# A change to a kernel

A Trainium2 kernel in Tile. Each change is traced through the code before it is run; then its result is given, and at the end why.

## The inputs

From the reference program:

~~~python
D_MODEL = 1024
BATCH = 1
SEQ = 1024
DEPTH = 1
DEC_BATCH = 8
DEC_SEQ = 8
PAST_LEN = 8192
PAGE_SIZE = 128
D_MIX = D_MODEL
D_A = D_MIX // 2
D_B = D_MIX - D_A
HEAD_A = 128
H_A = D_A // HEAD_A
DK = HEAD_A
DV = HEAD_A
HEAD_B = 128
H_B = D_B // HEAD_B
CHUNK_A = 64
CHUNK_B = 128
D_IN = 4 * D_A + 3 * D_B
EPS = 1e-6
kernel_name = "hymba_hgrn2_chunkmlp_step"
_first_inputs = setup_inputs
_narrow_inputs = setup_inputs
_drawn_inputs = setup_inputs
def setup_inputs(seed: int = 0) -> dict:
    key = jax.random.key(seed)
    ks = jax.random.split(key, 14)
    f32 = jnp.float32
    x_prompt = jax.random.normal(ks[0], (BATCH, SEQ, D_MODEL), f32)
    x_sample = jax.random.normal(ks[1], (DEC_BATCH, DEC_SEQ, D_MODEL), f32)
    state_hgrn = 0.3 * jax.random.normal(ks[2], (DEPTH, DEC_BATCH, H_A, DK, DV), f32)
    norm_g = 1.0 + 0.02 * jax.random.normal(ks[3], (DEPTH, D_MODEL), f32)
    w_in = jax.random.normal(ks[4], (DEPTH, D_MODEL, D_IN), f32) * D_MODEL ** -0.5
    lb_logits = 0.5 * jax.random.normal(ks[5], (DEPTH + 1, D_A), f32)
    hgrn_norm_g = 1.0 + 0.02 * jax.random.normal(ks[6], (DEPTH, D_A), f32)
    sgu_ln_g = 1.0 + 0.02 * jax.random.normal(ks[7], (DEPTH, D_B), f32)
    sgu_ln_b = 0.02 * jax.random.normal(ks[8], (DEPTH, D_B), f32)
    w_s = jax.random.normal(ks[9], (DEPTH, H_B, CHUNK_B, CHUNK_B), f32) * CHUNK_B ** -0.5
    b_s = 1.0 + 0.1 * jax.random.normal(ks[10], (DEPTH, H_B, CHUNK_B), f32)
    w_out = jax.random.normal(ks[11], (DEPTH, D_MIX, D_MODEL), f32) * D_MIX ** -0.5
    final_norm_g = 1.0 + 0.02 * jax.random.normal(ks[12], (D_MODEL,), f32)
    return {"x_prompt": x_prompt, "x_sample": x_sample, "state_hgrn": state_hgrn,
            "norm_g": norm_g, "w_in": w_in, "lb_logits": lb_logits,
            "hgrn_norm_g": hgrn_norm_g, "sgu_ln_g": sgu_ln_g, "sgu_ln_b": sgu_ln_b,
            "w_s": w_s, "b_s": b_s, "w_out": w_out, "final_norm_g": final_norm_g}
def setup_inputs(seed=0):
    import zlib
    import numpy as np
    out = dict(_first_inputs(seed))
    spreads = {}
    factors = {}
    for name, (base, spread) in spreads.items():
        noise = np.random.default_rng([zlib.crc32(name.encode()), seed]).standard_normal(out[name].shape)
        drawn = base * np.exp(spread * noise) if base else spread * noise
        out[name] = __import__('jax').numpy.asarray(drawn.astype(out[name].dtype))
    for name, factor in factors.items():
        out[name] = (out[name] * factor).astype(out[name].dtype)
    return out
def setup_inputs(seed=0):
    out = dict(_narrow_inputs(seed))
    wider = {'hgrn_norm_g': 8.4, 'sgu_ln_g': 3.18, 'sgu_ln_b': 3.33, 'final_norm_g': 3.25}
    for name, times in wider.items():
        mean = out[name].mean()
        out[name] = (mean + times * (out[name] - mean)).astype(out[name].dtype)
    return out
def setup_inputs(seed=0):
    import zlib
    import numpy as np
    out = dict(_drawn_inputs(seed))
    spreads = {}
    factors = {}
    for name, (base, spread) in spreads.items():
        noise = np.random.default_rng([zlib.crc32(name.encode()), seed]).standard_normal(out[name].shape)
        drawn = base * np.exp(spread * noise) if base else spread * noise
        out[name] = __import__('jax').numpy.asarray(drawn.astype(out[name].dtype))
    for name, factor in factors.items():
        out[name] = (out[name] * factor).astype(out[name].dtype)
    return out
~~~

## The kernel

This version passes the check below. Parts that the changes do not touch are left out, as marked.

~~~python
from collections import deque
from contextlib import ExitStack
import numpy as np
import concourse.bass as bass
import concourse.tile as tile
from concourse import mybir
from concourse._compat import with_exitstack
F32 = mybir.dt.float32
F32R = mybir.dt.float32r
AF = mybir.ActivationFunctionType
ALU = mybir.AluOpType
AX = mybir.AxisListType
PSUM = bass.MemoryType.PSUM
P = 128
D = 1024
KD = 8
SEQ = 1024
NB = 8
NS = 64
T = SEQ + NS
NH = 4
NT = 9
EPS = 1e-6
HALVES = (slice(0, 512), slice(512, 1024))
SPLIT = 4
GELU_C = 0.044715
GELU_S = 2.0 * 0.7978845608028654 * GELU_C
GROUPS = ((0, 384, 3), (384, 768, 3), (768, 1088, 2))
Q_COL, F_COL, I_COL, ZA_COL, U_COL, V_COL, ZB_COL = (512 * j for j in range(7))
def build_consts():
    parts, cols, at = [], {}, 0
    def put(name, a):
        nonlocal at
        full = np.zeros((P, a.shape[1]), np.float32)
        full[: a.shape[0]] = a
        parts.append(full)
        cols[name] = (at, at + a.shape[1])
        at += a.shape[1]
    s = np.arange(P)[:, None]
    sl = s % 32
    def versions(block, sub, t):
        n = block // sub
        out = []
        for b in range(32 // block):
            for gap in range(1, n):
                for j in range(gap, n):
                    for r in range(sub):
                        out.append((b * block + j * sub + r, b * n + j - gap))
        return out
    def level(block, sub):
        ls = versions(block, sub, None)
        return np.concatenate([(sl // sub == blk) for _, blk in ls], axis=1)
    put("ident", np.eye(P))
    diag = (sl == np.arange(32)[None, :])
    m1 = []
    for gap in (1, 2, 3):
        for b in range(8):
            for r in range(gap, 4):
                m1.append(sl == 4 * b + r - gap)
    m1 = np.concatenate([diag] + m1, axis=1)
    half = np.concatenate([(sl < 16)] * 16, axis=1)
    put("mask", np.concatenate([m1, level(16, 4), half], axis=1))
    m4 = np.concatenate([(sl // 4 == 2 * b) for b in range(4) for _ in range(4)], axis=1)
    put("mask_s", np.concatenate([m1, m4], axis=1))
    put("blk", (s // 32 == np.arange(P)[None, :] // 32))
    put("tril", (np.arange(P)[None, :] <= s))
    put("seq", (s // 8 == np.arange(8)[None, :]))
    put("seq2", (s % 64 // 8 == np.arange(8)[None, :]))
    put("four", np.broadcast_to((np.arange(P)[None, :] // 32 == np.arange(P)[None, :] % 32 // 8), (P, P)))
    put("rep", (np.arange(64)[None, :] % 8 == s)[:8])
    return np.concatenate(parts, axis=1), cols
CONSTS, CCOL = build_consts()
@with_exitstack
def trunk(ctx, tc, x_prompt, x_sample, state, norm_g, w_in, lb_logits, hgrn_g, ln_g, ln_b, w_s, b_s, w_out,
          final_g, consts, y_prompt, y_sample, st_prompt, st_sample, vc_prompt, vc_sample):
    nc = tc.nc
    V, S, G, PE = nc.vector, nc.scalar, nc.gpsimd, nc.tensor
    GATE, BLK, LOW = V, G, V
    mmul = PE.matmul
    xp = x_prompt[0]
    xs = x_sample.rearrange("b t d -> (b t) d")
    yp = y_prompt[0]
    ys = y_sample.rearrange("b t d -> (b t) d")
    win = w_in[0]
    wout = w_out[0]
    tiles = [(i * P, P) for i in range(8)] + [(SEQ, NS)]
    ctx.enter_context(tc.manual_schedule(engines={mybir.EngineType.PE}))
    keep = ctx.enter_context(tc.tile_pool(name="keep", bufs=1))
    wst = ctx.enter_context(tc.tile_pool(name="wst", bufs=2))
    hpool = tc.alloc_tile_pool(name="hpool", bufs=1, side="right")
    we = tc.alloc_tile_pool(name="we", bufs=3, side="right")
    psm = ctx.enter_context(tc.tile_pool(name="psm", bufs=3, space=PSUM))
    pss = ctx.enter_context(tc.tile_pool(name="pss", bufs=1, space=PSUM))
    psx = ctx.enter_context(tc.tile_pool(name="psx", bufs=3, space=PSUM))
    def bank(pool, name):
        return pool.tile([P, 512], F32, tag=pool.name, name=name)
    def mult(o, a, b, eng=V):
        eng.tensor_tensor(o, a, b, op=ALU.mult)
    idt = keep.tile([P, P], F32, name="idt")
    cst = keep.tile([P, CONSTS.shape[1] - P], F32, name="cst")
    def const(name):
        a, b = CCOL[name]
        return cst[:, a - P:b - P]
    half_c = keep.tile([P, 8], F32, name="half_c")
    euler = keep.tile([P, 8], F32, name="euler")
    vm = keep.tile([P, 8, 9 * P], F32, name="vm")
    vis = keep.tile([P, 512], F32, name="vis")
    hT = hpool.tile([P, 2, KD, T], F32R, name="hT")
    col12 = keep.tile([P, 12], F32, name="col12")
    lb = keep.tile([P, NH], F32, name="lb")
    lb1 = keep.tile([P, NH], F32, name="lb1")
    qs = keep.tile([P, 8, 80], F32, name="qs")
    fs = keep.tile([P, NH, NS], F32, name="fs")
    ks = keep.tile([P, NH, NS], F32, name="ks")
    zs = keep.tile([P, NH, NS], F32, name="zs")
    wtm = tc.alloc_tile_pool(name="wtm", bufs=8, reuse_waits="tile")
    px = tc.alloc_tile_pool(name="px", bufs=1, reuse_waits="tile")
    hs = wtm.tile([P, KD, 2, NS], F32R, tag="hs", bufs=1, name="hs")
    xts = {}
    def load_x(i):
        t0, n = tiles[i]
        xt = px.tile([P, D], F32, tag="xt", bufs=3, name=f"xt{i}")
        x = xp[t0:t0 + n] if i < 8 else xs
        for c in (HALVES if i == 0 else (slice(0, D),)):
            nc.sync.dma_start(xt[:n, c], x[:, c])
        xts[i] = xt
    def rsqrt_mean(out, ss, n_cols, count, rows=P):
        G.tensor_scalar(out, ss, 1.0 / count, EPS, op0=ALU.mult, op1=ALU.add)
        G.tensor_tensor(out, out, half_c[:rows, :n_cols], op=ALU.pow)
    load_x(0)
    gB = px.tile([P, D], F32, name="gB")
    nc.sync.dma_start(gB, norm_g[0].partition_broadcast(P))
    nc.sync.dma_start(idt, consts[:, 0:P])
    warm = px.tile([P, 512], F32, tag="fb", name="warm")[:, :P]
    V.memset(warm, 0.0)
# ... lines 136 to 139 left out
    def warm_up(times):
        for _ in range(times):
            mmul(wps[:, :P], lhsT=warm, rhs=warm, start=True, stop=True)
    warm_up(12)
    def square_x(i):
        n = tiles[i][1]
        xt = xts[i]
        xn = px.tile([P, D], F32, tag="xn", bufs=2, name=f"xn{i}")
        ss = px.tile([P, 2], F32, tag="ss", bufs=2, name=f"ss{i}")
        if i == 0:
            for b, c in enumerate(HALVES):
                S.activation(xn[:, c], xt[:, c], AF.Square, accum_out=ss[:, b:b + 1])
            V.tensor_scalar(ss[:, 0:1], ss[:, 0:1], D * EPS, None, op0=ALU.add)
            V.tensor_scalar(ss[:, 0:1], ss[:, 0:1], ss[:, 1:2], 1.0 / D, op0=ALU.add, op1=ALU.mult)
            G.tensor_tensor(ss[:, 0:1], ss[:, 0:1], half_c[:, 0:1], op=ALU.pow)
        else:
            S.activation(xn[:n], xt[:n], AF.Square, accum_out=ss[:n, 0:1])
            rsqrt_mean(ss[:n, 0:1], ss[:n, 0:1], 1, D, n)
        xts[i] = (xt, xn, ss)
    def scale_x(i, b):
        n = tiles[i][1]
        xt, xn, ss = xts[i]
        c = slice(512 * b, 512 * b + 512)
        V.scalar_tensor_tensor(xn[:n, c], xt[:n, c], ss[:n, 0:1], gB[:n, c], op0=ALU.mult, op1=ALU.mult)
    turned_x = {}
    def turn_x(i, b):
        n = tiles[i][1]
        xn = xts[i][1]
        ps = bank(psx, f"xps{i}_{b}")
        pv = ps.rearrange("p (k t) -> p k t", k=4)
        for k in range(4):
            PE.transpose(pv[:, k, :n], xn[:n, (4 * b + k) * P:(4 * b + k + 1) * P], idt[:n, :n])
        turned_x[i, b] = pv[:, :, :n]
    def high_x(i, b):
        t0, n = tiles[i]
        S.activation(hT[:, 0, 4 * b:4 * b + 4, t0:t0 + n], turned_x[i, b], AF.Copy)
    def low_x(i, b):
        t0, n = tiles[i]
        hi, lo = (hT[:, j, 4 * b:4 * b + 4, t0:t0 + n] for j in range(2))
        V.tensor_tensor(lo, turned_x.pop((i, b)), hi.bitcast(F32), op=ALU.subtract)
        if i == 8:
            S.activation(hs[:, 4 * b:4 * b + 4, 0], hi.bitcast(F32), AF.Copy)
            S.activation(hs[:, 4 * b:4 * b + 4, 1], lo.bitcast(F32), AF.Copy)
    def norm_x(i):
        square_x(i)
        for b in range(2):
            scale_x(i, b)
    def rows_x(i):
        for b in range(2):
            turn_x(i, b)
            high_x(i, b)
            low_x(i, b)
    wparts = {}
    def load_wtm(col, k, stage):
        st = stage[0].tile([P, 512], F32, tag=stage[1], name=f"wst{col}_{k}")
        nc.sync.dma_start(st, win[k * P:(k + 1) * P, col:col + 512])
        hi = wtm.tile([P, 512], F32R, tag="wth", name=f"wth{col}_{k}")
        lo = wtm.tile([P, 512], F32R, tag="wtl", name=f"wtl{col}_{k}")
        wparts[col, k] = (hi, lo, st)
    def high_wtm(col, k):
        hi, lo, st = wparts[col, k]
        S.activation(hi, st, AF.Copy)
    def low_wtm(col, k, eng):
        hi, lo, st = wparts[col, k]
        eng.tensor_tensor(lo, st, hi.bitcast(F32), op=ALU.subtract)
        wparts[col, k] = (hi, lo)
    def tm_part(ps, col, i, ks):
        t0, n = tiles[i]
        for k in ks:
            wh, wl = wparts[col, k]
            h, l = (hT[:, j, k, t0:t0 + n] for j in range(2))
            if i < 8:
                pairs = ((h, wh), (l, wh), (h, wl))
            else:
                pairs = ((hs[:, k].rearrange("p j t -> p (j t)"), wh), (h, wl))
            for p, (a, w) in enumerate(pairs):
                m = P if p == 0 else n
                mmul(ps[:m], lhsT=a, rhs=w, start=(k == 0 and p == 0), stop=(k == 7 and p == len(pairs) - 1),
                     skip_group_check=i == 8)
    def tm_group(col, i):
        ps = bank(psm, f"tm{col}_{i}")
        tm_part(ps, col, i, range(KD))
        return ps
    def folded(pool, ps, name, tags):
        a = pool.tile([P, 512], F32, tag=tags[0], bufs=tags[1], name=f"{name}a")
        b = pool.tile([P, 512], F32, tag=tags[2], bufs=tags[3], name=f"{name}b")
        S.activation(a, ps, AF.Copy)
        nc.sync.dma_start(b[:NS], a[NS:])
        nc.sync.dma_start(b[NS:], a[:NS])
        return a, b
    def evac_i(i, ps):
        if i < 8:
            S.activation(vm[:, 0:4, i * P:i * P + P], ps.rearrange("p (h e) -> p h e", h=NH), AF.Copy)
        else:
            a, b = folded(px, ps, "ifold", ("fa", 1, "fb", 1))
            V.tensor_tensor(vis, a, b, op=ALU.add)
    stages = [(we, "weh")] * 3 + [(we, "wel")] * 3 + [(wst, "wst")] * 2
    seq = [0, 1, 2, 3, 8, 4, 5, 6, 7]
    for k in range(KD):
        load_wtm(I_COL, k, stages[k])
        if k == 3:
            load_x(1)
    load_x(2)
    nc.sync.dma_start(cst, consts[:, P:])
    ps0 = bank(psm, "tmi0")
    with tc.manual_schedule(engines={mybir.EngineType.DVE, mybir.EngineType.Activation}):
# ... lines 246 to 278 left out
        low_x(1, 1)
        tm_part(ps0, I_COL, 0, range(5, KD))
    evac_i(0, ps0)
    norm_x(2)
    load_x(3)
    for a in range(1, NT):
# ... lines 285 to 290 left out
        if a + 1 < NT:
            rows_x(seq[a + 1])
        tm_part(ps, I_COL, seq[a], range(4, KD))
        evac_i(seq[a], ps)
    for k in range(KD):
        load_wtm(V_COL, k, stages[k])
        high_wtm(V_COL, k)
        low_wtm(V_COL, k, G if k in (3, 6) else V)
    px.release()
    pv_ = tc.alloc_tile_pool(name="pv", bufs=1, reuse_waits="tile")
    bsB = pv_.tile([P, NH, P], F32, name="bsB")
    lnB = [pv_.tile([P, 512], F32, name=f"lnB{j}") for j in range(2)]
    WT = pv_.tile([P, NH, P], F32, name="WT")
    WTs = pv_.tile([NS, NH, NB, 8], F32, name="WTs")
    rows = pv_.tile([12, P], F32, name="rows12")
    ws = pv_.tile([P, NH, P], F32, tag="va", bufs=2, name="ws")
# ... lines 307 to 312 left out
    def small_setup_1():
# ... lines 314 to 317 left out
        m = pv_.tile([P, NH], F32, name="lbm")
        e = pv_.tile([P, 2, NH], F32, name="lbe")
        V.tensor_tensor(m, l0, l1, op=ALU.max)
        V.tensor_tensor(e[:, 0], l0, m, op=ALU.subtract)
        V.tensor_tensor(e[:, 1], l1, m, op=ALU.subtract)
        ef = e.rearrange("p a b -> p (a b)")
        G.tensor_tensor(ef, euler, ef, op=ALU.pow)
# ... lines 325 to 329 left out
    def small_setup_2():
        ps = bank(psx, "psw")
        pv = ps.rearrange("p (h t) -> p h t", h=NH)
        for h in range(NH):
            PE.transpose(pv[:, h], ws[:, h], idt)
        S.activation(WT, pv, AF.Copy)
    def small_setup_3():
        ps = bank(psx, "psws")
        pv = ps[:NS, :32].rearrange("p (h t) -> p h t", h=NH)
        w8 = pv_.tile([8, NH, 8], F32, name="w8")
        V.tensor_copy(w8, WT[0:8, :, 0:8])
        mmul(ps[:NS, :32], lhsT=const("rep")[:8], rhs=w8.rearrange("p h t -> p (h t)"), start=True, stop=True)
        for h in range(NH):
            mult(WTs[:, h], pv[:, h].unsqueeze(1).to_broadcast([NS, NB, 8]),
                 const("seq")[:NS].unsqueeze(2).to_broadcast([NS, NB, 8]))
    vns = {}
    def evac_v(i, ps):
        n = tiles[i][1]
        if i == 8:
            fa, fb = folded(pv_, ps, "vfold", ("fa", 1, "fb", 1))
            src = fb[:n]
            V.tensor_tensor(src, fa[:n], fb[:n], op=ALU.add)
        else:
            src = ps[:n]
        a = pv_.tile([P, 512], F32, tag="va", bufs=2, name=f"va{i}")[:n]
        vn = pv_.tile([P, 512], F32, tag="vg", bufs=4, name=f"vg{i}")[:n]
        S.activation(a, src, AF.Square)
        V.scalar_tensor_tensor(a, a, 1.0 / GELU_C, src, op0=ALU.add, op1=ALU.mult)
        S.activation(a, a, AF.Sigmoid, scale=GELU_S)
        mult(vn, a, src)
        st = pv_.tile([P, 6], F32, tag="bst", bufs=2, name=f"bst{i}")[:n]
        mv = pv_.tile([P, 2], F32, tag="bmv", bufs=2, name=f"bmv{i}")[:n]
        rs = pv_.tile([P, 1], F32, tag="brs", bufs=2, name=f"brs{i}")[:n]
        V.bn_stats(st, vn)
        V.bn_aggr(mv, st)
        rsqrt_mean(rs, mv[:, 1:2], 1, 1.0, n)
        V.tensor_scalar(vn, vn, mv[:, 0:1], rs, op0=ALU.subtract, op1=ALU.mult)
        mult(vn, vn, lnB[0][:n])
        V.tensor_tensor(vn, vn, lnB[1][:n], op=ALU.add)
        if i == 7:
            nc.sync.dma_start(vc_prompt.rearrange("a b t h e -> (a b t) (h e)"), vn)
        if i == 8:
            nc.sync.dma_start(vc_sample.rearrange("a b t h e -> (a b t) (h e)"), vn)
        vns[i] = vn
    def mix(i):
# ... lines 375 to 378 left out
        for h in range(NH):
            rhs = WT[:, h] if i < 8 else WTs[:, h].rearrange("p b t -> p (b t)")
            mmul(pv[:, h], lhsT=vn[:, h * P:(h + 1) * P], rhs=rhs, start=True, stop=True)
        if i < 8:
            V.tensor_tensor(vm[:, 4:8, t0:t0 + n], pv, bsB, op=ALU.add)
        else:
            for h in range(NH):
                V.tensor_tensor(vm[:, 4 + h, t0:t0 + n].rearrange("p (b t) -> p b t", b=NB),
                                pv[:, h].rearrange("p (b t) -> p b t", b=NB),
                                bsB[:, h, 0:8].unsqueeze(1).to_broadcast([P, NB, 8]), op=ALU.add)
    order = []
    for h in range(NH):
        order += [(kind, h, g) for g in range(3) for kind in ("f", "q")]
        order += [(kind, h, g) for kind in ("u", "zb") for g in range(3)]
    order += [("za", h, g) for h in range(NH) for g in range(3)]
    col_of = {"f": F_COL, "q": Q_COL, "u": U_COL, "zb": ZB_COL, "za": ZA_COL}
    e_tiles = list(dict.fromkeys((kind, h) for kind, h, _ in order))
    wes = {}
    def load_we():
        if not e_tiles:
            return []
        kind, h = e_tiles.pop(0)
        col = col_of[kind] + P * h
        hi = we.tile([P, KD, P], F32R, tag="weh", name=f"weh{kind}{h}")
        lo = we.tile([P, KD, P], F32R, tag="wel", name=f"wel{kind}{h}")
        wes[kind, h] = (hi, lo)
        halves = []
        for b in range(2):
            st = wst.tile([P, 4, P], F32, tag="wst", name=f"wes{kind}{h}_{b}")
            nc.sync.dma_start(st, win[b * 512:(b + 1) * 512, col:col + P].rearrange("(k p) e -> p k e", p=P))
            halves.append((hi[:, 4 * b:4 * b + 4], lo[:, 4 * b:4 * b + 4], st))
        return halves
    def split_we(hi, lo, st, eng=G):
        S.activation(hi, st, AF.Copy)
        yield
        eng.tensor_tensor(lo, st, hi.bitcast(F32), op=ALU.subtract)
        yield
    def et_part(ps, kind, h, g, ks):
        a, b, _ = GROUPS[g]
        hi, lo = wes[kind, h]
        for k in ks:
            for p, (wt, j) in enumerate(((hi, 0), (hi, 1), (lo, 0))):
                mmul(ps[:, :b - a], lhsT=wt[:, k], rhs=hT[:, j, k, a:b], start=(k == 0 and p == 0), stop=(k == 7 and p == 2))
    def et_group(kind, h, g):
        ps = bank(psm, f"{kind}{h}_{g}")
        et_part(ps, kind, h, g, range(KD))
        return ps
# ... lines 426 to 445 left out
    pw = ctx.enter_context(tc.tile_pool(name="pw", bufs=1, reuse_waits="tile"))
    pe = ctx.enter_context(tc.tile_pool(name="pe", bufs=1, reuse_waits="tile"))
    ph = tc.alloc_tile_pool(name="ph", bufs=1, reuse_waits="tile")
    def sigmoid(ps, scale=1.0, src=None):
        n = ps.shape[1]
        sg = pe.tile([P, 384], F32, tag="sg", bufs=3, name="sg")[:, :n]
        S.activation(sg, ps if src is None else src, AF.Sigmoid, scale=scale)
        return sg
    units = {}
    born = deque()
    def evac_f(h, g, ps):
# ... lines 457 to 459 left out
        fk = ph.tile([P, 2, 384], F32, tag="fk", bufs=3, name=f"fk{h}_{g}")
# ... lines 461 to 465 left out
        S.activation(k, f, AF.Copy, bias=1.0, scale=-1.0)
# ... lines 467 to 470 left out
    def evac_q(h, g, ps):
# ... lines 472 to 474 left out
        qv = ph.tile([P, 12, 80], F32, tag="qv1", bufs=3, name=f"qv1_{h}_{g}")
# ... lines 476 to 485 left out
    def evac_u(h, g, ps):
        a, b, _ = GROUPS[g]
        ps = ps[:, :b - a]
        x2 = pe.tile([P, 384], F32, tag="sg", bufs=3, name="x2")[:, :b - a]
# ... lines 490 to 502 left out
    def evac_zb(h, g, ps):
        a, b, _ = GROUPS[g]
        ps = ps[:, :b - a]
        sg = sigmoid(ps)
        yield
        mult(sg, sg, ps)
        yield
        m = vm[:, 4 + h, a:b]
        mult(m, m, sg, GATE)
        yield
# ... lines 513 to 532 left out
    def level1(q1, f, k, k4, nblk):
        f4 = f.rearrange("p (b r) -> p b r", r=4)
        n4 = f4.shape[1]
        p2 = ph.tile([P, 192], F32, tag="p2", name="p2")[:, :2 * n4].rearrange("p (b r) -> p b r", r=2)
        a4 = ph.tile([P, 96], F32, tag="a4", name="a4")[:, :n4]
# ... lines 538 to 566 left out
    def level1_scores(d, pv, nc2):
        bc = lambda a, b, r: umask[:, a:b].rearrange("p (b r) -> p b r", r=r).unsqueeze(1).to_broadcast(
            [P, nc2, (b - a) // r, r])
        mult(d, pv[:, :, 0:32], mask[:, 0:32].unsqueeze(1).to_broadcast([P, nc2, 32]))
        yield
        d4 = d.rearrange("p c (b r) -> p c b r", r=4)
        for a, b, r in ((32, 56, 3), (56, 72, 2), (72, 80, 1)):
            V.copy_predicated(d4[:, :, :, 4 - r:4], bc(a, b, r), pv[:, :, a:b].rearrange("p c (b r) -> p c b r", r=r))
            yield
    states, plan = {}, {}
    class Unit:
        def __init__(self, h, g, qv, f, k):
            self.h, self.g, self.qv, self.f, self.k = h, g, qv, f, k
            self.t0, _, self.nch = GROUPS[g]
            self.n = 128 * self.nch
            self.c0 = self.t0 // P
            s = 3 * NH * h + 4 * g + 6
            self.window = (s - 4, s)
            self.todo, self.per = self.factors(), ((8, 4), (8, 4), (8, 4), (8, 4))
            for lag, stage in enumerate((self.scores, self.keys, self.updates, self.outputs, None, self.turn)):
                if stage:
                    plan.setdefault(s + lag, []).append(stage)
        def new(self, tag, cols, bufs=1):
            return ph.tile([P, cols], F32, tag=tag, bufs=bufs, name=f"{tag}_{self.h}_{self.g}")
        def factors(self):
# ... lines 592 to 660 left out
            seg = lambda o: q32[:, :, o:o + 32]
            ab = lambda j: a[:, :, j:j + 1].to_broadcast([P, nch, 32])
            a64 = new("a64", 6)[:, :2 * nch].rearrange("p (c j) -> p c j", j=2)
            a96 = new("a96", 3)[:, :nch]
# ... lines 665 to 693 left out
        def scores(self):
            n, nch = self.n, self.nch
            q4, q16, q32 = self.q4, self.q16, self.q32
            ps = pss.tile([P, 1024], F32, tag="pss", name=f"sc{self.h}_{self.g}")
            pv = ps[:, :256 * nch].rearrange("p (c x) -> p c x", c=nch)
            for c in range(nch):
                o = lambda j, lo, hi: pv[32 * j:32 * j + 32, c, lo:hi]
                w = lambda k, j: k[:, 128 * c + 32 * j:128 * c + 32 * j + 32]
                for j in range(4):
                    mmul(o(j, 0, 80), lhsT=w(self.k, j), rhs=self.qv[:, 4 * c + j], start=True, stop=True)
# ... lines 704 to 707 left out
                for j in range(4):
                    t = 128 * c + 32 * j
                    mmul(o(j, 128, 144), lhsT=w(self.k16, j), rhs=q16[:, t + 16:t + 32], start=True, stop=True)
                for j, (lo, hi) in enumerate(((32, 128), (128, 192), (192, 224))):
                    mmul(o(j, 144 + 32 * j, 240), lhsT=w(self.k32, j), rhs=q32[:, c, lo:hi], start=True, stop=True)
            yield
            self.st = self.new("ring", 512, 4)[:, :n].rearrange("p (c j t) -> p c j t", c=nch, j=4)
            self.pv = pv
            d = ph.tile([P, 3, 32], F32, tag="d", bufs=2, name=f"d{self.h}_{self.g}")[:, :nch]
# ... lines 717 to 726 left out
            yield
            mult(self.st, d.unsqueeze(2).to_broadcast([P, nch, 4, 32]), blk.unsqueeze(1).to_broadcast([P, nch, 4, 32]), BLK)
            yield
        def keys(self):
# ... lines 731 to 737 left out
            yield
            sf = self.st.rearrange("p c j t -> p c (j t)")
            for j in range(3):
                S.activation(sf[32 * j:32 * j + 32, :, 32 * j + 32:], self.pv[32 * j:32 * j + 32, :, 144 + 32 * j:240], AF.Copy)
                yield
        def updates(self):
            h, g, nch = self.h, self.g, self.nch
            ps = bank(psx, f"u{h}_{g}")
            for c in range(nch):
                mmul(ps[:, c * P:c * P + P], lhsT=self.kt[:, c * P:c * P + P], rhs=vm[:, h, (self.c0 + c) * P:(self.c0 + c + 1) * P],
                     start=True, stop=True)
            yield
            sn = ph.tile([P, 3, P], F32, tag="S", bufs=2, name=f"S{h}_{g}")
            prev = states.get(h)
            self.s_in = [prev]
            for c in range(nch):
                u = ps[:, c * P:c * P + P]
                if prev is None:
                    V.tensor_copy(sn[:, c], u)
                else:
                    V.scalar_tensor_tensor(sn[:, c], prev, self.a128[:, c:c + 1], u, op0=ALU.mult, op1=ALU.add)
                prev = sn[:, c]
                self.s_in.append(prev)
                yield
            states[h] = prev
            if g == 2:
                nc.sync.dma_start(st_prompt[0, 0, h], prev)
        def outputs(self):
            h, g, n, nch = self.h, self.g, self.n, self.nch
            ps = bank(psx, f"o{h}_{g}")
            for c in range(nch):
                o = ps[:, c * P:c * P + P]
                s0 = self.s_in[c]
                mmul(o, lhsT=self.st[:, c].rearrange("p j t -> p (j t)"), rhs=vm[:, h, (self.c0 + c) * P:(self.c0 + c + 1) * P],
                     start=True, stop=s0 is None)
                if s0 is not None:
                    mmul(o, lhsT=self.q128[:, c * P:c * P + P], rhs=s0, start=False, stop=True)
            yield
# ... lines 776 to 787 left out
        def turn(self):
            h, n = self.h, self.n
            ps = bank(psx, f"ot{h}_{self.g}")
            for c in range(self.nch):
                PE.transpose(ps[:, c * P:c * P + P], self.on[:, c * P:c * P + P], idt)
            yield
            S.activation(vm[:, h, self.t0:self.t0 + n], ps[:, :n], AF.Copy, scale=col12[:, 8 + h:9 + h])
            yield
    class Sample:
        def __init__(self):
            s = 3 * NH * (NH - 1) + 4 * 2 + 6 + 3
            self.window = (s - 3, s)
            self.todo, self.per = self.factors(), ((8, 4), (8, 4), (8, 4))
            plan.setdefault(s, []).append(self.scores)
            for j in range(6):
                plan.setdefault(s + 1 + j, []).append(lambda j=j: self.step(j))
        def new(self, tag, cols, bufs=1, dtype=F32):
            return ph.tile([P, cols], dtype, tag=tag, bufs=bufs, name=f"s_{tag}")
        def factors(self):
# ... lines 807 to 838 left out
            S.activation(vh, vis, AF.Copy)
            V.tensor_tensor(vh[NS:], vis[NS:], vh[NS:].bitcast(F32), op=ALU.subtract)
            yield
            self.vh = vh
            yield from self.queries(0)
            yield from self.values(0)
        def scores(self):
            both = pss.tile([P, 1024], F32, tag="pss", name="s_sc")
            pv = both[:, :192].rearrange("p (c x) -> p c x", c=2)
            self.po = both[:, 512:]
            for p in range(2):
                w = lambda k, j: k[:, 128 * p + 32 * j:128 * p + 32 * j + 32]
                for j in range(4):
                    mmul(pv[32 * j:32 * j + 32, p, 0:80], lhsT=w(self.k, j), rhs=qs[:, 4 * p + j], start=True, stop=True)
# ... lines 853 to 860 left out
            d = ph.tile([P, 3, 32], F32, tag="d", bufs=2, name="s_d")[:, :2]
# ... lines 862 to 865 left out
            yield
            self.st = self.new("k128", 384)[:, :256].rearrange("p (c j t) -> p c j t", c=2, j=4)
            mult(self.st, d.unsqueeze(2).to_broadcast([P, 2, 4, 32]), blk.unsqueeze(1).to_broadcast([P, 2, 4, 32]), BLK)
            yield
            kh = self.new("on", 512, dtype=F32R)
            kl = self.new("kt", 512, dtype=F32R)
            S.activation(kh, ps, AF.Copy)
            V.tensor_tensor(kl[:NS], ps[:NS], kh[:NS].bitcast(F32), op=ALU.subtract)
            G.memset(kl[NS:].bitcast(F32), 0.0)
            yield
            self.kh, self.kl = kh, kl
        def load(self, p):
            for hh in range(2):
                for x in range(2):
                    tag, bufs, n = ("qv1", 3, 960) if hh == 0 else ("ring", 4, 512)
                    s0 = ph.tile([P, n], F32, tag=tag, bufs=bufs, name=f"s0_{p}{hh}{x}")[:, :512].rearrange(
                        "p (b v) -> p b v", b=4)
                    nc.sync.dma_start(s0, state[0, 4 * x:4 * x + 4, 2 * p + hh].rearrange("b k v -> k b v"))
                    self.s0[2 * p + hh, x] = s0
        def queries(self, p):
            qm = ph.tile([P, 672], F32, tag="qv32", name=f"qm_{p}")[:, :512].rearrange("p (j b t) -> p j b t", j=4, b=4)
            four = const("four").rearrange("p (b t) -> p b t", b=4)
            for j in range(4):
                mult(qm[:, j], self.q8[:, 128 * p + 32 * j:128 * p + 32 * j + 32].unsqueeze(1).to_broadcast([P, 4, 32]), four, BLK)
                yield
            self.qm[p] = qm
        def values(self, h):
            for x in range(2):
                vb = ph.tile([P, 4, P], F32R, tag="fk", bufs=3, name=f"vb_{h}_{x}")
                mult(vb, self.vh[:, h * P:h * P + P].bitcast(F32).unsqueeze(1).to_broadcast([P, 4, P]),
                     const("seq2")[:, 4 * x:4 * x + 4].unsqueeze(2).to_broadcast([P, 4, P]))
                self.vb[h, x] = vb
                yield
        def step(self, j):
# ... lines 900 to 902 left out
            if j in (1, 2, 3, 4):
                after.append(self.state(j - 1))
                next(after[-1])
            if j == 5:
                after.append(self.turn())
                next(after[-1])
            yield
            if j == 4:
                after.append(self.outputs())
            for a in after:
                yield from a
# ... lines 914 to 918 left out
        def rows(self, p):
            po, qm = self.po[:, p * P:p * P + P], self.qm[p]
            for j in range(4):
                h = 2 * p + j // 2
                mmul(po[32 * j:32 * j + 32], lhsT=self.st[:, p, j], rhs=vis[:, h * P:h * P + P], start=True, stop=False)
            for b in range(4):
                for j in range(4):
                    mmul(po[32 * j:32 * j + 32], lhsT=qm[:, j, b], rhs=self.s0[2 * p + j // 2, j % 2][:, b], start=False,
                         stop=b == 3)
        def state(self, h):
            pus = []
            for x in range(2):
# ... lines 931 to 933 left out
                mmul(pu, lhsT=self.kl[:, h * P:h * P + P], rhs=vf, start=False, stop=True)
                pus.append(pu)
            yield
            for x, pu in enumerate(pus):
                four = slice(4 * x, 4 * x + 4)
                s0 = self.s0[h, x]
                for b in range(4):
                    V.scalar_tensor_tensor(s0[:, b], s0[:, b], self.a8[:, NB * h + 4 * x + b:NB * h + 4 * x + b + 1],
                                           pu[:, b * P:b * P + P], op0=ALU.mult, op1=ALU.add)
                    yield
                nc.sync.dma_start(st_sample[0, four, h].rearrange("b k v -> k b v"), s0)
        def outputs(self):
            on = self.new("k32", 256)
            ss = self.new("oss", 3, 2)[:, :2]
            for p in range(2):
                S.activation(on[:, p * P:p * P + P], self.po[:, p * P:p * P + P], AF.Square, accum_out=ss[:, p:p + 1])
            rsqrt_mean(ss, ss, 2, P)
            yield
            for p in range(2):
                S.activation(on[:, p * P:p * P + P], self.po[:, p * P:p * P + P], AF.Copy, scale=ss[:, p:p + 1])
            self.on = on
            yield
        def turn(self):
            ps = bank(psx, "s_ot")
            for p in range(2):
                PE.transpose(ps[:, p * P:p * P + P], self.on[:, p * P:p * P + P], idt)
            yield
            for h in range(NH):
                o, g = ps[:, h * NS:h * NS + NS], col12[:, 8 + h:9 + h]
                turned[h] = True
                if h in gated:
                    V.scalar_tensor_tensor(vm[:, h, SEQ:T], o, g, zs[:, h], op0=ALU.mult, op1=ALU.mult)
                else:
                    V.tensor_scalar(vm[:, h, SEQ:T], o, g, None, op0=ALU.mult)
                yield
    wo = {}
    def load_wo(pool, k, stage, lo_eng):
        hi = pool.tile([P, D], F32R, name=f"woh{k}")
        lo = pool.tile([P, D], F32R, name=f"wol{k}")
        for b in range(2):
            c = slice(512 * b, 512 * b + 512)
            st = stage[0].tile([P, 512], F32, tag=stage[1], bufs=stage[2], name=f"wos{k}_{b}")
            nc.sync.dma_start(st, wout[k * P:(k + 1) * P, c])
            S.activation(hi[:, c], st, AF.Copy)
            lo_eng.tensor_tensor(lo[:, c], st, hi[:, c].bitcast(F32), op=ALU.subtract)
        wo[k] = (hi, lo)
    def round_robin(threads):
        threads = [t for t in threads if t is not None]
        while threads:
            for t in list(threads):
                try:
                    next(t)
                except StopIteration:
                    threads.remove(t)
    FACTORS, FACTORS_S = 45, 36
    def share(unit, n):
        for _ in range(n):
            try:
                next(unit.todo)
            except StopIteration:
                unit.todo = None
                return
            yield
    def quota(m, part):
        while born and (m >= born[0].window[1] or born[0].todo is None):
            assert born[0].todo is None
            born.popleft()
        if not born or m < born[0].window[0]:
            return None
        unit = born[0]
        if part == 1 and m == unit.window[1] - 1:
            return share(unit, 999)
        return share(unit, unit.per[m - unit.window[0]][part])
    splits = deque()
    groups = list(first)
    B = {mybir.EngineType.DVE, mybir.EngineType.Activation, mybir.EngineType.Pool}
    with tc.manual_schedule(engines=B):
        for m in range(len(order) + 1):
            stages = [stage() for stage in plan.get(m, ())]
            if 3 <= m < len(order):
                kind, h, g = order[m]
                ps = bank(psm, f"{kind}{h}_{g}")
                groups.append(ps)
                et_part(ps, kind, h, g, range(SPLIT))
            for stage in stages:
                next(stage)
            if 3 <= m < len(order):
                et_part(ps, kind, h, g, range(SPLIT, KD))
            if m < len(order) and order[m][2] == 2:
                splits.extend(load_we())
            ready = []
            if m:
                kind, h, g = order[m - 1]
                ready.append(evac[kind](h, g, groups[m - 1]))
                next(ready[0])
            round_robin(ready + [quota(m, 0)])
            round_robin(stages + [quota(m, 1)] + ([split_we(*splits.popleft(), LOW)] if splits else []))
            if m == 49:
                load_wo(pw, 4, (wst, "wst", 2), V)
    while born:
        assert born.popleft().todo is None
    assert not splits and max(plan) <= len(order)
    ph.release()
    pc1 = ctx.enter_context(tc.tile_pool(name="pc1", bufs=1, reuse_waits="tile"))
    for k in (5, 6, 7):
        load_wo(pc1, k, (pc1, "wos", 6), V)
    split = {}
    def split_m(i):
        t0, n = tiles[i]
        t = pc1.tile([P, 2, 8, P], F32R, tag="mhl", bufs=2, name=f"mhl{i}")
        if i < 8:
            hi, lo = t[:, 0], t[:, 1]
        else:
            t = t.rearrange("p j k t -> p (j k t)")[:, :1024].rearrange("p (k j t) -> p k j t", j=2, t=NS)
            hi, lo = t[:, :, 0], t[:, :, 1]
        S.activation(hi, vm[:, :, t0:t0 + n], AF.Copy)
        V.tensor_tensor(lo, vm[:, :, t0:t0 + n], hi.bitcast(F32), op=ALU.subtract)
        split[i] = t
    we.release()
    hpool.release()
    pc = tc.alloc_tile_pool(name="pc", bufs=1, side="right", reuse_waits="tile")
    cseq = [0, 1, 2, 3, 8, 4, 5, 6, 7]
    xrs = {}
    def load_r(i):
        t0, n = tiles[i]
        xr = pc.tile([P, D], F32, tag="xr", bufs=2, name=f"xr{i}")
        nc.sync.dma_start(xr[:n], xp[t0:t0 + n] if i < 8 else xs)
        xrs[i] = xr
    split_m(0)
    split_m(1)
    for k in range(4):
        load_wo(pc, k, (pc1, "wos", 6), V)
    load_r(0)
    fgB = pc.tile([P, D], F32, name="fgB")
    nc.sync.dma_start(fgB, final_g.partition_broadcast(P))
    load_r(1)
    korder = [4, 5, 6, 7, 0, 1, 2, 3]
    def out_part(ps, i, c, ks):
        n = tiles[i][1]
        mt = split[i]
        for k in ks:
            wh, wl = wo[k]
            if i < 8:
                pairs = ((mt[:, 0, k], wh), (mt[:, 1, k], wh), (mt[:, 0, k], wl))
            else:
                pairs = ((mt[:, k].rearrange("p j t -> p (j t)"), wh), (mt[:, k, 0], wl))
            for p, (a, w) in enumerate(pairs):
                mm = P if p == 0 or i < 8 else n
                mmul(ps[:mm, :c.stop - c.start], lhsT=a, rhs=w[:, c], start=(k == korder[0] and p == 0),
                     stop=(k == korder[-1] and p == len(pairs) - 1), skip_group_check=i == 8)
    def finish(i, parts):
        t0, n = tiles[i]
        xr = xrs.pop(i)
        r = pc.tile([P, D], F32, tag="r", bufs=2, name=f"r{i}")
        junk = pc.tile([P, 512], F32, tag="junk", bufs=2, name=f"junk{i}")
        ss = pc.tile([P, 4], F32, tag="fss", bufs=2, name=f"fss{i}")
        for j, (ps, c) in enumerate(parts):
            w = c.stop - c.start
            V.tensor_tensor(r[:n, c], ps[:n, :w], xr[:n, c], op=ALU.add)
            if i == 8:
                fa = pc.tile([P, 512], F32, tag="junk", bufs=2, name=f"cfa{j}")
                S.activation(fa[NS:, :w], ps[NS:, :w], AF.Copy)
                nc.sync.dma_start(fa[:NS, :w], fa[NS:, :w])
                V.tensor_tensor(r[:n, c], r[:n, c], fa[:n, :w], op=ALU.add)
            S.activation(junk[:n, :w], r[:n, c], AF.Square, accum_out=ss[:n, j:j + 1])
            if j + 1 < len(parts):
                if j:
                    V.tensor_tensor(ss[:n, 0:1], ss[:n, 0:1], ss[:n, j:j + 1], op=ALU.add)
                else:
                    V.tensor_scalar(ss[:n, 0:1], ss[:n, 0:1], D * EPS, None, op0=ALU.add)
            else:
                V.tensor_scalar(ss[:n, 0:1], ss[:n, 0:1], ss[:n, j:j + 1], 1.0 / D, op0=ALU.add, op1=ALU.mult)
                G.tensor_tensor(ss[:n, 0:1], ss[:n, 0:1], half_c[:n, 0:1], op=ALU.pow)
            mult(r[:n, c], r[:n, c], fgB[:n, c])
        y = yp[t0:t0 + n] if i < 8 else ys
        for lo, hi, act in ((0, 320, False), (640, 1024, True), (320, 640, False)):
            if act:
                S.activation(r[:n, lo:hi], r[:n, lo:hi], AF.Copy, scale=ss[:n, 0:1])
            else:
                V.tensor_scalar(r[:n, lo:hi], r[:n, lo:hi], ss[:n, 0:1], None, op0=ALU.mult)
            if i == cseq[-1]:
                nc.sync.dma_start(y[:, lo:hi], r[:n, lo:hi])
        if i != cseq[-1]:
            nc.sync.dma_start(y, r[:n])
    parts = {}
    early = [(0, 0), (0, 1), (1, 0)]
    for i, b in early:
        parts[i, b] = bank(psm, f"out{i}_{b}")
        out_part(parts[i, b], i, HALVES[b], korder[:4])
    for i, b in early:
        out_part(parts[i, b], i, HALVES[b], korder[4:])
    for a, i in enumerate(cseq):
        cols = HALVES if a < NT - 1 else (slice(0, 512), slice(512, 768), slice(768, 1024))
        got = []
        for b, c in enumerate(cols):
            if (i, b) not in parts:
                parts[i, b] = bank(psm, f"out{i}_{b}")
                out_part(parts[i, b], i, c, korder)
            got.append((parts.pop((i, b)), c))
        if a + 2 < NT:
            load_r(cseq[a + 2])
            split_m(cseq[a + 2])
        finish(i, got)
    pc.release()
_INS = ["x_prompt", "x_sample", "state_hgrn", "norm_g", "w_in", "lb_logits", "hgrn_norm_g", "sgu_ln_g", "sgu_ln_b",
        "w_s", "b_s", "w_out", "final_norm_g"]
_OUTS = [(1, SEQ, D), (NB, 8, D), (1, 1, NH, P, P), (1, NB, NH, P, P), (1, 1, P, NH, P), (1, NB, 8, NH, P)]
def kernel(**inputs):
    import concourse.bacc as bacc
    from concourse.bass_utils import run_bass_kernel_spmd
    nc = bacc.Bacc("TRN2", target_bir_lowering=False, num_devices=1)
    arrays, args = {}, []
    for name in _INS:
        a = np.ascontiguousarray(inputs[name])
        arrays[f"in_{name}"] = a
        args.append(nc.dram_tensor(f"in_{name}", a.shape, mybir.dt.from_np(a.dtype), kind="ExternalInput").ap())
    arrays["in_consts"] = CONSTS
    args.append(nc.dram_tensor("in_consts", CONSTS.shape, F32, kind="ExternalInput").ap())
    for i, shape in enumerate(_OUTS):
        args.append(nc.dram_tensor(f"out_{i}", shape, F32, kind="ExternalOutput").ap())
    with tile.TileContext(nc) as tc:
        trunk(tc, *args)
    r = run_bass_kernel_spmd(nc, [arrays], core_ids=[0])
    return tuple(r.results[0][f"out_{i}"] for i in range(len(_OUTS)))
~~~

## The check

Each version is built for the chip and then run in the instruction-level simulator with its race detector on. The run must end, and the outputs must be finite and agree with the reference within bounds. A version can fail by a data race, a semaphore race, a deadlock, NaN or inf, wrong values, a read of memory that it has not written, or a refusal by the build. The simulator fills memory that was never written with NaN and refuses most reads of bytes that still belong to an earlier tile. Tile gives a tile its slot at its first write; tiles of one tag take their slots in the order in which the code first writes them, while other ready work may be reordered; a deadlock over slots is found when the kernel is built.

## Change 1, to the kernel above

~~~diff
--- before.py
+++ after.py
@@ -87,8 +87,8 @@
     ctx.enter_context(tc.manual_schedule(engines={mybir.EngineType.PE}))
     keep = ctx.enter_context(tc.tile_pool(name="keep", bufs=1))
     wst = ctx.enter_context(tc.tile_pool(name="wst", bufs=2))
+    we = ctx.enter_context(tc.tile_pool(name="we", bufs=3, side="right"))
     hpool = tc.alloc_tile_pool(name="hpool", bufs=1, side="right")
-    we = tc.alloc_tile_pool(name="we", bufs=3, side="right")
     psm = ctx.enter_context(tc.tile_pool(name="psm", bufs=3, space=PSUM))
     pss = ctx.enter_context(tc.tile_pool(name="pss", bufs=1, space=PSUM))
     psx = ctx.enter_context(tc.tile_pool(name="psx", bufs=3, space=PSUM))
@@ -966,17 +966,6 @@
                 else:
                     V.tensor_scalar(vm[:, h, SEQ:T], o, g, None, op0=ALU.mult)
                 yield
-    wo = {}
-    def load_wo(pool, k, stage, lo_eng):
-        hi = pool.tile([P, D], F32R, name=f"woh{k}")
-        lo = pool.tile([P, D], F32R, name=f"wol{k}")
-        for b in range(2):
-            c = slice(512 * b, 512 * b + 512)
-            st = stage[0].tile([P, 512], F32, tag=stage[1], bufs=stage[2], name=f"wos{k}_{b}")
-            nc.sync.dma_start(st, wout[k * P:(k + 1) * P, c])
-            S.activation(hi[:, c], st, AF.Copy)
-            lo_eng.tensor_tensor(lo[:, c], st, hi[:, c].bitcast(F32), op=ALU.subtract)
-        wo[k] = (hi, lo)
     def round_robin(threads):
         threads = [t for t in threads if t is not None]
         while threads:
@@ -1004,6 +993,33 @@
         if part == 1 and m == unit.window[1] - 1:
             return share(unit, 999)
         return share(unit, unit.per[m - unit.window[0]][part])
+    wo = {}
+    def load_wo(k, pool=None, stage=None):
+        if k == 4:
+            hi, lo = (pw.tile([P, D], F32R, name=f"wo{j}{k}") for j in range(2))
+        elif k < 4 or k == 7:
+            hi, lo = (pool.tile([P, D], F32R, name=f"wo{j}{k}") for j in range(2))
+        else:
+            hi, lo = (we.tile([P, KD, P], F32R, tag=t, name=f"{t}_o{k}").rearrange("p k e -> p (k e)") for t in ("weh", "wel"))
+        wo[k] = (hi, lo)
+        halves = []
+        for b in range(2):
+            c = slice(512 * b, 512 * b + 512)
+            st = stage() if stage else wst.tile([P, 512], F32, tag="wst", name=f"wos{k}_{b}")
+            nc.sync.dma_start(st, wout[k * P:(k + 1) * P, c])
+            halves.append((hi[:, c], lo[:, c], st))
+        return halves
+    firsts = []
+    def split_first():
+        firsts.extend(we.tile([P, KD, P], F32R, tag=t, name=f"mf{t}").rearrange("p k e -> p (k e)").rearrange(
+            "p (k t) -> p k t", k=4) for t in ("weh", "wel"))
+        hi, lo = firsts
+        for t in range(2):
+            c = slice(t * P, t * P + P)
+            S.activation(hi[:, :, c], vm[:, 4:8, c], AF.Copy)
+            yield
+            V.tensor_tensor(lo[:, :, c], vm[:, 4:8, c], hi[:, :, c].bitcast(F32), op=ALU.subtract)
+            yield
     splits = deque()
     groups = list(first)
     B = {mybir.EngineType.DVE, mybir.EngineType.Activation, mybir.EngineType.Pool}
@@ -1020,24 +1036,38 @@
             if 3 <= m < len(order):
                 et_part(ps, kind, h, g, range(SPLIT, KD))
             if m < len(order) and order[m][2] == 2:
-                splits.extend(load_we())
+                splits.extend((m + 1, a) for a in load_we())
+            if m in (48, 50, 56):
+                splits.extend((m + 1, a) for a in load_wo(4 + (48, 50, 56).index(m)))
             ready = []
             if m:
                 kind, h, g = order[m - 1]
                 ready.append(evac[kind](h, g, groups[m - 1]))
                 next(ready[0])
             round_robin(ready + [quota(m, 0)])
-            round_robin(stages + [quota(m, 1)] + ([split_we(*splits.popleft(), LOW)] if splits else []))
-            if m == 49:
-                load_wo(pw, 4, (wst, "wst", 2), V)
+            late = []
+            if splits and splits[0][0] <= m:
+                late.append(split_we(*splits.popleft()[1], LOW))
+            if m == 54:
+                late.append(split_first())
+            round_robin(stages + [quota(m, 1)] + late)
     while born:
         assert born.popleft().todo is None
     assert not splits and max(plan) <= len(order)
     ph.release()
     pc1 = ctx.enter_context(tc.tile_pool(name="pc1", bufs=1, reuse_waits="tile"))
-    for k in (5, 6, 7):
-        load_wo(pc1, k, (pc1, "wos", 6), V)
     split = {}
+    def split_wo(k, pool, stage=None):
+        for a in load_wo(k, pool, stage):
+            list(split_we(*a, V))
+    def split_01():
+        t = pc1.tile([P, 2, 8, P], F32R, tag="mhl", bufs=2, name="mhl01").rearrange("p j k t -> p j (k t)").rearrange(
+            "p j (k t) -> p j k t", k=4)
+        S.activation(t[:, 0], vm[:, 0:4, 0:2 * P], AF.Copy)
+        V.tensor_tensor(t[:, 1], vm[:, 0:4, 0:2 * P], t[:, 0].bitcast(F32), op=ALU.subtract)
+        for i in range(2):
+            c = slice(i * P, i * P + P)
+            split[i] = lambda j, k, c=c: t[:, j, k, c] if k < 4 else firsts[j][:, k - 4, c]
     def split_m(i):
         t0, n = tiles[i]
         t = pc1.tile([P, 2, 8, P], F32R, tag="mhl", bufs=2, name=f"mhl{i}")
@@ -1048,9 +1078,12 @@
             hi, lo = t[:, :, 0], t[:, :, 1]
         S.activation(hi, vm[:, :, t0:t0 + n], AF.Copy)
         V.tensor_tensor(lo, vm[:, :, t0:t0 + n], hi.bitcast(F32), op=ALU.subtract)
-        split[i] = t
-    we.release()
+        if i < 8:
+            split[i] = lambda j, k: t[:, j, k]
+        else:
+            split[i] = lambda j, k: t[:, k].rearrange("p j t -> p (j t)") if j is None else t[:, k, j]
     hpool.release()
+    split_wo(7, pc1)
     pc = tc.alloc_tile_pool(name="pc", bufs=1, side="right", reuse_waits="tile")
     cseq = [0, 1, 2, 3, 8, 4, 5, 6, 7]
     xrs = {}
@@ -1059,10 +1092,9 @@
         xr = pc.tile([P, D], F32, tag="xr", bufs=2, name=f"xr{i}")
         nc.sync.dma_start(xr[:n], xp[t0:t0 + n] if i < 8 else xs)
         xrs[i] = xr
-    split_m(0)
-    split_m(1)
+    split_01()
     for k in range(4):
-        load_wo(pc, k, (pc1, "wos", 6), V)
+        split_wo(k, pc, lambda: pc1.tile([P, 512], F32, tag="wos", bufs=6, name="wos"))
     load_r(0)
     fgB = pc.tile([P, D], F32, name="fgB")
     nc.sync.dma_start(fgB, final_g.partition_broadcast(P))
@@ -1074,9 +1106,9 @@
         for k in ks:
             wh, wl = wo[k]
             if i < 8:
-                pairs = ((mt[:, 0, k], wh), (mt[:, 1, k], wh), (mt[:, 0, k], wl))
+                pairs = ((mt(0, k), wh), (mt(1, k), wh), (mt(0, k), wl))
             else:
-                pairs = ((mt[:, k].rearrange("p j t -> p (j t)"), wh), (mt[:, k, 0], wl))
+                pairs = ((mt(None, k), wh), (mt(0, k), wl))
             for p, (a, w) in enumerate(pairs):
                 mm = P if p == 0 or i < 8 else n
                 mmul(ps[:mm, :c.stop - c.start], lhsT=a, rhs=w[:, c], start=(k == korder[0] and p == 0),
@@ -1119,7 +1151,9 @@
     early = [(0, 0), (0, 1), (1, 0)]
     for i, b in early:
         parts[i, b] = bank(psm, f"out{i}_{b}")
-        out_part(parts[i, b], i, HALVES[b], korder[:4])
+        out_part(parts[i, b], i, HALVES[b], korder[:3])
+    for i, b in early:
+        out_part(parts[i, b], i, HALVES[b], korder[3:4])
     for i, b in early:
         out_part(parts[i, b], i, HALVES[b], korder[4:])
     for a, i in enumerate(cseq):
~~~

### Trace

1. The diff, in order.
 - `we` moves below `hpool` on the right side and stays open to the end. Tags `weh` and `wel` keep `bufs=3`.
 - `load_wo` becomes a function that returns halves. k=4 uses `pw`, k=5 and 6 use `we`, and k=7 and k<4 use a passed pool.
 - `split_first` takes one `weh` and one `wel` tile for `vm[:, 4:8, 0:256]`.
 - Splits carry an earliest trip, `m + 1`. `load_wo` is called at m=48, 50 and 56, and `split_first` at m=54.
 - After the loop, `split_wo` and `split_01` appear, and `split[i]` becomes a callable.
 - `we.release()` goes.
 - `out_part` uses `mt(j, k)`, and the early groups run in three passes.

2. Pool order and space. `we` is now opened before `hpool` on the right, so `hpool.release()` frees the top of that side and `pc` goes above `we`. `hpool` holds 2*8*1088*4 = 69632 bytes. `pc` holds eight 4096-byte weight tiles, two `xr`, `fgB`, two `r`, two `junk` and small tiles, about 57 KB. It fits where `hpool` stood. `pc1` loses the tiles of k=5 and 6. No growth threatens the limit.

3. The `order` list by number. Each head h<4 takes 12 entries: f and q alternate over 0..5, u takes 6..8, zb takes 9..11. Then za starts at 48: za0 at 48-50, za1 at 51-53, za2 at 54-56, za3 at 57-59. `len(order)` is 60. `et_part` at trip m reads `wes[kind, h]`, so each za tile is read on PE through those trips, and za3's last read is the second `et_part` of m=59.

4. When are the za tiles loaded? `load_we` runs where `order[m][2] == 2`: m = 4, 5, 8, 11, then +12 three times, then 50, 53, 56, 59. The loads before the loop are in left-out lines. With three preloaded, which is what three slots hold, the seventeen loop loads end with za0 at 41, za1 at 44, za2 at 47 and za3 at 50. The finding below is tested against other preload counts too.

5. Does the delayed split come too late for a reader? One half is popped per trip: za2 at 48 and 49, wo4 at 50 and 51, za3 at 52 and 53, wo5 at 54 and 55, wo6 at 57 and 58. An early trip: zb0, loaded at m=4, splits at 5 and 6 and is first read at m=9. A middle trip: f3, loaded at 29, splits at 31 and 32 and is first read at 36. za3 is split by 53 and read at 57. All halves are written before their readers, and the queue is empty after 58, so `assert not splits` holds.

6. `wst` staging. Its two slots rotate in the order of the loads: za2, wo4, za3, wo5, wo6. Each wait is on an earlier split of the same queue order, so the DMAs of wo5 wait for the za3 splits at 52 and 53. That resolves without PE.

7. Slots of `weh`, three in all. First writes come in code order: za2 at 48, za3 at 52, wo5 at 54 (`S.activation(hi, st, AF.Copy)`), then mf at 54, wo6 at 57. In the round-robin of m=54, `split_we` precedes `split_first` in `late`, so wo5 is written first. za3 took the slot of za0, free after the PE reads of m=50. wo5 takes that of za1, free after m=53. What does mf take? The remaining slots belong to za2, read until m=56, and za3, read until m=59. mf must wait for za2's last read, which lies two trips later.

8. Can PE reach m=56 while Activation waits at mf? The loop runs under `manual_schedule(engines=B)` with DVE, Activation and Pool, and PE is manual from the start, so each keeps code order. PSUM first: `psm` has three banks. m=55 needs the bank of 52, evacuated at m=53. m=56 needs the bank of 53, evacuated in the first `round_robin` of m=54, ahead of `late`. So the `psm` banks alone do not block PE.

9. The other PE work stands between. At m=55, PE issues `Unit.turn` of h=3, g=2 (s=50, lag 5), one `psx` bank, and `Sample.step(1)`, which runs `next` on `state(0)`. `pus` collects two `pu` tiles, which `updates` and `turn` style banks suggest are `psx`; their allocation is in left-out lines of `state`. At m=56, `step(2)` starts `state(1)`, with two more. If they are `psx`, three banks are held by m=55 and are emptied by `S.activation(vm[:, h, ...], ps[:, :n], ...)` and the `V.scalar_tensor_tensor` of `state(0)`. These follow mf on Activation, and follow the mf `V.tensor_tensor(lo...)` on DVE, which itself reads mf's `hi`. The second `et_part` of m=56, the last read of za2, stands behind `state(1)`. That would be a cycle, but one line of it is unseen, so a test without that line follows.

10. The same question at wo6, independent of the preload count. After m=57 the code wants four tiles of `weh` alive: wo5, mf and wo6, all read by `out_part` after the loop, and za3, read at 57-59. There are three slots and `we` is never released. wo6's `hi` is written at m=57, so it must wait until za3's second `et_part` of m=59 is done. Could PE get there?

11. At m=59 PE does `et_part(range(SPLIT))`, then `next(stage)` on `step(5)`, which is `self.turn()`: `PE.transpose(ps[...], self.on[...], idt)`. `self.on` is written by `outputs`, appended when j == 4, in the stage remainder of m=58, by `S.activation(on..., AF.Copy, scale=ss...)`. On Activation that stands after the wo6 `S.activation(hi, st, AF.Copy)` of m=57. Only then does `et_part(ps, kind, h, g, range(SPLIT, KD))` read za3 for the last time.
 - So wo6's write waits for za3's last read, that read waits on PE behind the transpose, the transpose waits for `self.on`, and `self.on` waits on Activation behind wo6's write. The ring closes on printed lines.

12. Can the order of slots rescue it? Tile gives slots at first write, in code order within a tag, and wo5 and mf both precede wo6. Neither is released before `out_part`. With one tile more or fewer preloaded, za3 is still read at 57-59 and the three new tiles still outlive it, so the count stays at four against three. `wel` has the same four users.

13. The remaining places. The zb rows of `vm[:, 4:8, 0:256]` are final by m=48, when the last `evac_zb` runs, so `split_first` reads finished data. `split_01` views an 8192-byte `mhl` tile as [P, 2, 4, 256], and its k<4 columns meet `firsts[j][:, k - 4, c]` for k>=4. The callable for tile 8 gives the joined [P, 128] view for `j is None`. The third operand `mt(0, k)` is `t[:, k, 0]`, as before. The early passes start at k=4 and end at k=3, so the start and stop flags stay whole.

14. Weighing. Operands, shapes and space hold, and the splits arrive in time. The one fault is over slots: wo6 needs a fourth `weh` slot while za3 still has reads to come, and Activation and PE, both held in code order, wait on each other. It does not depend on timing, and an earlier stall at mf is likely too. A slot deadlock is found while the kernel is built, before any value is computed. The forecast is a deadlock.

Verdict before the run: it deadlocks (chance of passing: 4 in 100).

### Result

The version deadlocked.

~~~text
DeadlockException: Deadlock detected!
Tile s0_101_5074 (needed by I-5075, InstDMACopy from kernel.py::883) is waiting for a slot of tag 'qv1' of pool 'ph' (bufs=3); all of that tag's slots are held by s0_000_4735, s0_001_4737, s0_100_5072.
Tile mfweh_5012 (needed by I-5014, InstActivation from kernel.py::1019) is waiting for a slot of tag 'weh' of pool 'we' (bufs=3); all of that tag's slots are held by weh_o5_4726, wehza2_4506, wehza3_4720.
Tile wos6_1_5124 (needed by I-5125, InstDMACopy from kernel.py::1009) is waiting for a slot of tag 'wst' of pool 'wst' (bufs=2); all of that tag's slots are held by wos5_1_4730, wos6_0_5122.
Tile s_u1_0_5102 (needed by I-5103, InstMatmult from kernel.py::933) is waiting for a slot of tag 'psx' of pool 'psx' (bufs=3); all of that tag's slots are held by ot3_2_5034, s_u0_0_5037, s_u0_1_5040.
If the tiles on a line above must be live at the same time, raise bufs= for their tag or give some of them another tag.
  line 1188, in kernel: with tile.TileContext(nc) as tc:
~~~

## Trying a fix

Steps 7 and 9 found this: mfweh_5012, for I-5014, is the m=54 first write; weh_o5_4726, wehza2_4506 and wehza3_4720 are its three holders. The s_u1_0_5102 line confirms step 9's psx ring. Step 10's shortage requires moving mf past za3's last read.

~~~diff
--- before.py
+++ after.py
@@ -1049,5 +1049,5 @@
             if splits and splits[0][0] <= m:
                 late.append(split_we(*splits.popleft()[1], LOW))
-            if m == 54:
+            if m == len(order):
                 late.append(split_first())
             round_robin(stages + [quota(m, 1)] + late)
~~~

wo5 keeps za1's slot, wo6 takes za2's at m=57 after the reads of m=56, and mf takes za3's at m=60 after those of m=59. No stage starts PE work at m=60, so no ring returns; wel follows the same order. Space is unchanged, and firsts is still filled before split_01 and out_part use it. The remaining risk is a fault in the code after the loop, which the deadlock hid. Chance of passing: 88 in 100.

The patched version passed the check.

The run confirms that with `split_first` at m=60 the build finds slots and the outputs hold in the simulator, though the patched version was not run on a chip. The patch cures the fault. It gives up the split of `firsts` beside the za trips. "requires moving mf past za3's last read" is false: mf could be written at m=57, after za2's last read, if wo6's first write moved to m=60 instead.

## Why change 1 failed

A held tile keeps its slot until its last access, and manually scheduled engines keep code order. So a first write may wait only for a read that PE can reach without work standing behind that write. The message and the code give this rule. Before the change, the only new tiles that the loop gave `weh` and `wel` were those of `load_we`; the weights of k=5 and 6 and the split operands lay in `pc1`, first written after the loop.

On a chip. The build stops while the instructions are being ordered, so no program exists and nothing reaches a chip.

The trace in hindsight. Step 9 drew the ring that the message prints; step 14 ranked another first. Its "The one fault is over slots: wo6 needs a fourth `weh` slot" is false: the build stopped with mf waiting, and wo6 is first written later in code order. Step 6, "That resolves without PE", is false: za3's splits write the slot that za0 gives up after PE's reads of m=50, as step 7 says.

The result settles step 9's doubt that `pu` comes from `psx`, and fits step 4's preload of three, which rested on left-out lines. Steps 10 and 11 give a further ring at wo6, which no run showed alone. The patched version lacks it: wo6 can take za2's slot at m=57, because mf is first written only at m=60.

To carry over. When new tiles join a tag whose slots a manually ordered loop still reads, list the holders at each new first write. Then check that the last read freeing a slot does not stand, on its own engine, behind work that waits for something done only after that write, such as the emptying of a PSUM bank or the writing of an operand.
